# First-part index decode of query block 0: both key halves in one pass, with the softmax weight step moved after the next search round

A Trainium2 kernel in raw Bass, reviewed for correctness before it was run.

## The reference

~~~python
import math, functools
import jax, jax.numpy as jnp
from jax import lax
import numpy as np
D_MODEL = 1024
BATCH = 1
SEQ = 512
DEPTH = 1
DEC_BATCH = 1
DEC_SEQ = 64
PAST_LEN = 1024
CHUNK = 64
Q_BLOCK = 128
FOX_HEADS = D_MODEL // 128
FOX_DH = 64
DIFF_HEADS = D_MODEL // 256
DIFF_DH = 64
FOX_W = FOX_HEADS * FOX_DH
DIFF_W = DIFF_HEADS * 2 * DIFF_DH
MIX_W = FOX_W + DIFF_W
IN_W = 3 * FOX_W + FOX_HEADS + 3 * DIFF_W
REL_BUCKETS = 32
REL_MAX_DIST = 128
PEER_HEADS = 8
PEER_KEYS = 128
PEER_EXPERTS = PEER_KEYS * PEER_KEYS
PEER_QDIM = 256
PEER_TOPK = 16
PEER_BLOCK = 128
LN_EPS = 1e-5
NEG_INF = -1e30
DEEP_ALPHA = (2 * DEPTH) ** 0.25
DEEP_BETA = (8 * DEPTH) ** -0.25
kernel_name = "hybrid_fox_diffattn_peer_stream_step"
def _layer_norm(x, g, b):
    xf = x.astype(jnp.float32)
    mu = jnp.mean(xf, -1, keepdims=True)
    var = jnp.mean(jnp.square(xf - mu), -1, keepdims=True)
    return ((xf - mu) * lax.rsqrt(var + LN_EPS) * g.astype(jnp.float32) + b.astype(jnp.float32)).astype(x.dtype)
def _rms_norm(x, g):
    xf = x.astype(jnp.float32)
    return (xf * lax.rsqrt(jnp.mean(jnp.square(xf), -1, keepdims=True) + LN_EPS) * g.astype(jnp.float32)).astype(x.dtype)
def _rel_bucket(rel):
    half = REL_BUCKETS // 2
    max_exact = half // 2
    ret = jnp.where(rel > 0, half, 0)
    n = jnp.abs(rel)
    nf = jnp.maximum(n, 1).astype(jnp.float32)
    large = max_exact + (jnp.log(nf / max_exact) / math.log(REL_MAX_DIST / max_exact) * (half - max_exact)).astype(jnp.int32)
    large = jnp.minimum(large, half - 1)
    return ret + jnp.where(n < max_exact, n, large)
def _sweep(block_fn, n_q):
    qblk = min(Q_BLOCK, n_q)
    nblk = n_q // qblk
    out = lax.map(lambda i: block_fn(i * qblk, qblk), jnp.arange(nblk))
    out = jnp.moveaxis(out, 0, 1)
    return out.reshape(out.shape[0], n_q, *out.shape[3:])
def _fox_attend(q, k, v, d_q, d_k, q_off):
    pos_k = jnp.arange(k.shape[1])
    d_qT = jnp.swapaxes(d_q, 1, 2)
    d_kT = jnp.swapaxes(d_k, 1, 2)
    scale = FOX_DH ** -0.5
    def block(s, qblk):
        qb = lax.dynamic_slice_in_dim(q, s, qblk, 1)
        dqb = lax.dynamic_slice_in_dim(d_qT, s, qblk, 2)
        pos_q = q_off + s + jnp.arange(qblk)
        logits = jnp.einsum('bqhd,bkhd->bhqk', qb, k, preferred_element_type=jnp.float32) * scale
        logits = logits + (dqb[..., :, None] - d_kT[..., None, :])
        mask = pos_k[None, :] <= pos_q[:, None]
        p = jax.nn.softmax(jnp.where(mask, logits, NEG_INF), axis=-1)
        return jnp.einsum('bhqk,bkhd->bqhd', p.astype(v.dtype), v)
    return _sweep(block, q.shape[1])
def _diff_attend(q1, q2, k1, k2, v, lam, rel_table, q_off):
    pos_k = jnp.arange(k1.shape[1])
    scale = DIFF_DH ** -0.5
    def block(s, qblk):
        pos_q = q_off + s + jnp.arange(qblk)
        bias = jnp.moveaxis(rel_table[_rel_bucket(pos_k[None, :] - pos_q[:, None])], -1, 0).astype(jnp.float32)
        mask = (pos_k[None, :] // CHUNK) <= (pos_q[:, None] // CHUNK)
        def probs(qx, kx):
            qb = lax.dynamic_slice_in_dim(qx, s, qblk, 1)
            lg = jnp.einsum('bqhd,bkhd->bhqk', qb, kx, preferred_element_type=jnp.float32) * scale + bias
            return jax.nn.softmax(jnp.where(mask, lg, NEG_INF), axis=-1)
        w = probs(q1, k1) - lam * probs(q2, k2)
        return jnp.einsum('bhqk,bkhe->bqhe', w.astype(v.dtype), v)
    return _sweep(block, q1.shape[1])
def _token_mixers(x, past, layer_idx, w_in, b_f, lam_q1, lam_k1, lam_q2, lam_k2, subln_g, w_out, rel_table):
    B, T, _ = x.shape
    h = x @ w_in
    cuts = [FOX_W, 2 * FOX_W, 3 * FOX_W, 3 * FOX_W + FOX_HEADS,
            3 * FOX_W + FOX_HEADS + DIFF_W, 3 * FOX_W + FOX_HEADS + 2 * DIFF_W]
    fq, fk, fv, fg, dq, dk, dv = jnp.split(h, cuts, axis=-1)
    fq = fq.reshape(B, T, FOX_HEADS, FOX_DH)
    fk = fk.reshape(B, T, FOX_HEADS, FOX_DH)
    fv = fv.reshape(B, T, FOX_HEADS, FOX_DH)
    logf = jax.nn.log_sigmoid(fg.astype(jnp.float32) + b_f.astype(jnp.float32))
    dq = dq.reshape(B, T, DIFF_HEADS, 2, DIFF_DH)
    dk = dk.reshape(B, T, DIFF_HEADS, 2 * DIFF_DH)
    dv = dv.reshape(B, T, DIFF_HEADS, 2 * DIFF_DH)
    if past is None:
        fk_all, fv_all, logf_all, dk_all, dv_all = fk, fv, logf, dk, dv
    else:
        c_fk, c_fv, c_lf, c_dk, c_dv = past
        fk_all = jnp.concatenate([c_fk, fk], axis=1)
        fv_all = jnp.concatenate([c_fv, fv], axis=1)
        logf_all = jnp.concatenate([c_lf.astype(jnp.float32), logf], axis=1)
        dk_all = jnp.concatenate([c_dk, dk], axis=1)
        dv_all = jnp.concatenate([c_dv, dv], axis=1)
    P = fk_all.shape[1] - T
    d_cum = jnp.cumsum(logf_all, axis=1)
    fox = _fox_attend(fq, fk_all, fv_all, d_cum[:, P:], d_cum, P)
    lam_init = 0.8 - 0.6 * math.exp(-0.3 * layer_idx)
    lam = (jnp.exp(jnp.sum(lam_q1.astype(jnp.float32) * lam_k1.astype(jnp.float32)))
           - jnp.exp(jnp.sum(lam_q2.astype(jnp.float32) * lam_k2.astype(jnp.float32))) + lam_init)
    dk_all = dk_all.reshape(dk_all.shape[0], dk_all.shape[1], DIFF_HEADS, 2, DIFF_DH)
    diff = _diff_attend(dq[..., 0, :], dq[..., 1, :], dk_all[..., 0, :], dk_all[..., 1, :], dv_all, lam, rel_table, P)
    diff = _rms_norm(diff, subln_g) * (1.0 - lam_init)
    mixed = jnp.concatenate([fox.reshape(B, T, FOX_W), diff.reshape(B, T, DIFF_W)], axis=-1)
    return mixed @ w_out, (fk, fv, logf, dk, dv)
def _peer(x, w_pq, sub_keys, u_tab, v_tab):
    B, T, D = x.shape
    n = B * T
    pad = (-n) % PEER_BLOCK
    xb = jnp.pad(x.reshape(n, D), ((0, pad), (0, 0))).reshape(-1, PEER_BLOCK, D)
    def block(xs):
        q = (xs @ w_pq).reshape(PEER_BLOCK, PEER_HEADS, 2, PEER_QDIM // 2)
        sc = jnp.einsum('thpd,hpnd->thpn', q, sub_keys, preferred_element_type=jnp.float32)
        s, i = lax.top_k(sc, PEER_TOPK)
        cand = (s[:, :, 0, :, None] + s[:, :, 1, None, :]).reshape(PEER_BLOCK, PEER_HEADS, PEER_TOPK * PEER_TOPK)
        cidx = (i[:, :, 0, :, None] * PEER_KEYS + i[:, :, 1, None, :]).reshape(PEER_BLOCK, PEER_HEADS, PEER_TOPK * PEER_TOPK)
        top, sel = lax.top_k(cand, PEER_TOPK)
        eidx = jnp.take_along_axis(cidx, sel, axis=-1)
        g = jax.nn.softmax(top, axis=-1)
        hid = jnp.einsum('td,thkd->thk', xs, u_tab[eidx])
        a = (g * jax.nn.gelu(hid.astype(jnp.float32), approximate=False)).astype(xs.dtype)
        return jnp.einsum('thk,thkd->td', a, v_tab[eidx])
    y = lax.map(block, xb).reshape(-1, D)[:n]
    return y.reshape(B, T, D)
def _trunk(x, past, w_in, b_f, lam_q1, lam_k1, lam_q2, lam_k2, subln_g, w_out, rel_bias,
           ln1_g, ln1_b, ln2_g, ln2_b, peer_wq, peer_subkeys, peer_u, peer_v):
    rows = []
    for l in range(DEPTH):
        past_l = None if past is None else tuple(c[l] for c in past)
        attn, new = _token_mixers(x, past_l, l, w_in[l], b_f[l], lam_q1[l], lam_k1[l], lam_q2[l], lam_k2[l],
                                  subln_g[l], w_out[l], rel_bias)
        x = _layer_norm(DEEP_ALPHA * x + attn, ln1_g[l], ln1_b[l])
        x = _layer_norm(DEEP_ALPHA * x + _peer(x, peer_wq[l], peer_subkeys[l], peer_u[l], peer_v[l]), ln2_g[l], ln2_b[l])
        rows.append(new)
    stacked = [jnp.stack(r, axis=0) for r in zip(*rows)]
    return x, stacked
def setup_inputs(seed: int = 0) -> dict:
    key = jax.random.key(seed)
    ks = jax.random.split(key, 32)
    f32 = jnp.float32
    nrm = lambda k, shape, s=1.0: jax.random.normal(k, shape, f32) * s
    col_scale = jnp.concatenate([
        jnp.ones((2 * FOX_W,), f32), jnp.full((FOX_W,), DEEP_BETA, f32),
        jnp.ones((FOX_HEADS + 2 * DIFF_W,), f32), jnp.full((DIFF_W,), DEEP_BETA, f32)])
    return {
        "x_prompt": nrm(ks[0], (BATCH, SEQ, D_MODEL)),
        "x_sample": nrm(ks[1], (DEC_BATCH, DEC_SEQ, D_MODEL)),
        "cache_fox_k": nrm(ks[2], (DEPTH, DEC_BATCH, PAST_LEN, FOX_HEADS, FOX_DH)),
        "cache_fox_v": nrm(ks[3], (DEPTH, DEC_BATCH, PAST_LEN, FOX_HEADS, FOX_DH), DEEP_BETA),
        "cache_fox_logf": jax.nn.log_sigmoid(jax.random.uniform(ks[4], (DEPTH, DEC_BATCH, PAST_LEN, FOX_HEADS), f32, 1.0, 5.0)),
        "cache_diff_k": nrm(ks[5], (DEPTH, DEC_BATCH, PAST_LEN, DIFF_HEADS, 2 * DIFF_DH)),
        "cache_diff_v": nrm(ks[6], (DEPTH, DEC_BATCH, PAST_LEN, DIFF_HEADS, 2 * DIFF_DH), DEEP_BETA),
        "w_in": nrm(ks[7], (DEPTH, D_MODEL, IN_W), D_MODEL ** -0.5) * col_scale,
        "b_f": jax.random.uniform(ks[8], (DEPTH, FOX_HEADS), f32, 1.0, 4.0),
        "lam_q1": nrm(ks[9], (DEPTH, DIFF_DH), 0.1),
        "lam_k1": nrm(ks[10], (DEPTH, DIFF_DH), 0.1),
        "lam_q2": nrm(ks[11], (DEPTH, DIFF_DH), 0.1),
        "lam_k2": nrm(ks[12], (DEPTH, DIFF_DH), 0.1),
        "subln_g": 1.0 + nrm(ks[13], (DEPTH, 2 * DIFF_DH), 0.02),
        "w_out": nrm(ks[14], (DEPTH, MIX_W, D_MODEL), MIX_W ** -0.5 * DEEP_BETA),
        "rel_bias": nrm(ks[15], (REL_BUCKETS, DIFF_HEADS), 0.5),
        "ln1_g": 1.0 + nrm(ks[16], (DEPTH, D_MODEL), 0.02),
        "ln1_b": nrm(ks[17], (DEPTH, D_MODEL), 0.02),
        "ln2_g": 1.0 + nrm(ks[18], (DEPTH, D_MODEL), 0.02),
        "ln2_b": nrm(ks[19], (DEPTH, D_MODEL), 0.02),
        "peer_wq": nrm(ks[20], (DEPTH, D_MODEL, PEER_HEADS * PEER_QDIM), D_MODEL ** -0.5),
        "peer_subkeys": nrm(ks[21], (DEPTH, PEER_HEADS, 2, PEER_KEYS, PEER_QDIM // 2), (PEER_QDIM // 2) ** -0.5),
        "peer_u": nrm(ks[22], (DEPTH, PEER_EXPERTS, D_MODEL), D_MODEL ** -0.5),
        "peer_v": nrm(ks[23], (DEPTH, PEER_EXPERTS, D_MODEL), DEEP_BETA),
    }
def reference(x_prompt, x_sample, cache_fox_k, cache_fox_v, cache_fox_logf, cache_diff_k, cache_diff_v,
              w_in, b_f, lam_q1, lam_k1, lam_q2, lam_k2, subln_g, w_out, rel_bias,
              ln1_g, ln1_b, ln2_g, ln2_b, peer_wq, peer_subkeys, peer_u, peer_v):
    y_prompt, (p_fk, p_fv, p_lf, p_dk, p_dv) = _trunk(
        x_prompt, None, w_in, b_f, lam_q1, lam_k1, lam_q2, lam_k2, subln_g, w_out, rel_bias,
        ln1_g, ln1_b, ln2_g, ln2_b, peer_wq, peer_subkeys, peer_u, peer_v)
    y_sample, (s_fk, s_fv, s_lf, s_dk, s_dv) = _trunk(
        x_sample, (cache_fox_k, cache_fox_v, cache_fox_logf, cache_diff_k, cache_diff_v),
        w_in, b_f, lam_q1, lam_k1, lam_q2, lam_k2, subln_g, w_out, rel_bias,
        ln1_g, ln1_b, ln2_g, ln2_b, peer_wq, peer_subkeys, peer_u, peer_v)
    return (y_prompt, y_sample, p_fk, p_fv, p_lf, p_dk, p_dv, s_fk, s_fv, s_lf, s_dk, s_dv)
_drawn_inputs = setup_inputs
def setup_inputs(seed=0):
    import zlib
    import numpy as np
    out = dict(_drawn_inputs(seed))
    spreads = {}
    factors = {'cache_fox_logf': 12.473,
     'lam_q1': 3.017,
     'lam_k1': 4.803,
     'subln_g': 2.709,
     'ln2_g': 8.337,
     'ln2_b': 8.215,
     'cache_fox_k': 2.668}
    for name, (base, spread) in spreads.items():
        noise = np.random.default_rng([zlib.crc32(name.encode()), seed]).standard_normal(out[name].shape)
        drawn = base * np.exp(spread * noise) if base else spread * noise
        out[name] = __import__('jax').numpy.asarray(drawn.astype(out[name].dtype))
    for name, factor in factors.items():
        out[name] = (out[name] * factor).astype(out[name].dtype)
    return out
~~~

## The kernel before

This version passed the check below.

Parts that the change does not touch are left out, as marked.

~~~python
from contextlib import ExitStack
import math
import numpy as np
import concourse.bass as bass
from concourse import mybir
ALU = mybir.AluOpType
ACT = mybir.ActivationFunctionType
AX = mybir.AxisListType
F32 = mybir.dt.float32
U32 = mybir.dt.uint32
P = 128
D = 1024
KT = D // P
SEQ, DEC, PAST = 512, 64, 1024
NBP = SEQ // P
NB = NBP + 1
FOX_HEADS, DH = 8, 64
GROUPS = 8
MATS = 2 * GROUPS
SKEYS = PAST + P
QSCALE = DH ** -0.5
MASKED = -1e30 / QSCALE
HEADS, NKEYS, TOPK = 8, 128, 16
HALVES = 2 * HEADS
CAND = TOPK * TOPK
SLOTS = HEADS * TOPK
NEG_MAX = -3.0e38
EPS = 1e-5
ALPHA = 2.0 ** 0.25
LAM_INIT = 0.8 - 0.6 * math.exp(-0.3 * 0)
BUCKETS, MAX_DIST = 32, 128
REACH = PAST + P
FLEN = REACH + SEQ
TPL = 2 * SEQ - P
PROMPT_PART = (REACH - (SEQ - P) - (P - 1), TPL + P - 1, P)
NEAR = PAST - MAX_DIST
SAMPLE_PART = (NEAR + P - (DEC - 1), MAX_DIST + DEC + DEC - 1, DEC)
SETUP_ROWS = 4
FCH = FLEN // SETUP_ROWS
SMP = NBP
LAST = NB - 1
WRING = 5
HELD = 4
O_STEPS = 14
M_STEPS, PAIR_STEPS = 6, 21
H_STEPS, O0_STEPS = 6, 9
SHARED = 2
XN = 2 * P + DEC
XCOLS = {2: slice(0, P), 3: slice(P, 2 * P), SMP: slice(2 * P, XN)}
Q_OUT = {0: 4, 1: 8, 3: 10, SMP: 12}
K_OUT, V_OUT = {0: 2, 1: 4, SMP: 5}, {0: 2, 1: 4, SMP: 5}
D_DONE = {0: 1, 1: 2, 2: 3, 3: 3, SMP: 4}
SH_V, SH_ALL = 2, 2 + HALVES // 2
LEFT = (6, 7)
LEFT_PART = (6, 8)
W_ORDER = {0: tuple(range(6)), 1: LEFT + tuple(range(6)), 2: tuple(range(HEADS)), SMP: tuple(range(HEADS))}
W_BASE = (0, 6, 14, 22, 30)
def w_base(p):
    return W_BASE[min(p, 3)]
def w_steps(p):
    return len(W_ORDER[p]) + 2
def x_steps(p):
    return {0: 13, 1: 13, SHARED: 54, 3: 2, SMP: 6}[p]
def parts_of(p):
    return ((0, 1), (1, 3), (3, 6), LEFT_PART) if p == 0 else ((0, search_heads(p)),) if p == SMP else ((0, 1), (1, 4), (4, 8))
def search_heads(p):
    return HEADS // 2 if p == SMP else HEADS
def t_plan(p):
    plan, ends = [], {h1 - 1: n for n, (_, h1) in enumerate(parts_of(p))}
    nh = search_heads(p)
    rounds = [(r if r < nh else None, r - 1 if r else None) for r in range(nh + 1)]
    if p < SMP:
        rounds = [(0, None), (None, 0), (1, None)] + rounds[2:]
    if p == 0:
        rounds = rounds[:8 - 1] + [(None, 5), (6, None), (7, 6), (None, 7)]
    for r in rounds:
        plan += [("round", r, s) for s in range(4)]
        if r[1] in ends:
            plan += [("decode", ends[r[1]], s) for s in range(5)]
    return plan
def t0_marks():
    out = []
    for steps, lo, hi in ((4, -27.3, -27.0), (4, -26.9, -26.5), (5, -25.2, -24.8), (4, -24.5, -22.0), (4, -21.0, 2.0),
                          (4, 4.0, 7.0), (5, 7.0, 10.0), (17, 10.0, 34.0), (17, 69.5, 86.0)):
        out += [lo + (k + 0.5) * (hi - lo) / steps for k in range(steps)]
    return out
SEARCH = {1: ((13, 88, 106), (21, 106, 136), (21, 136, 176)),
          2: ((13, 211, 222), (21, 222, 250), (21, 250, 309)),
          3: ((13, 348, 359), (21, 359, 384), (21, 384, 434))}
def pair_marks(lo):
    return [lo + m for m in (0.5, 2.0, 3.5, 5.0, 6.5)] + [lo + 8.0 + 1.3 * c for c in range(KT)]\
        + [lo + m for m in (18.8, 20.0, 21.2, 23.2, 24.4, 26.4, 27.6, 28.6)]
def even(steps, lo, hi):
    return [lo + (k + 0.5) * (hi - lo) / steps for k in range(steps)]
def shared_marks(lo, hi):
    out, parts = [], ((2, 2.2), (16, 21.8), (2 * MATS, 36.2), (4, 2.8))
    at, unit = lo, (hi - lo) / sum(width for _, width in parts)
    for steps, width in parts:
        out += even(steps, at, at + unit * width)
        at += unit * width
    return out
PART_BASE = [sum(len(parts_of(q)) for q in range(p)) for p in range(NB + 1)]
def part_at(p, at):
    if p == SMP:
        return PART_BASE[NB]
    return PART_BASE[p] + 1 + next(n for n, (_, h1) in enumerate(parts_of(p)) if at < h1 * TOPK)
PART_STARTS = {(p, h0 * TOPK if p < SMP else 0) for p in range(NB) for h0, _ in parts_of(p)}
URING, VRING = 6, 6
GUESTS, GUEST_FROM, GUEST_TO = 2, 28, 86
V_GUESTS = 1
U_MORE, V_MORE = ((GUEST_FROM, GUESTS), (288, 1), (330, 6), (376, 2)), ((GUEST_FROM, V_GUESTS), (282, 3), (330, 4), (372, 3))
D_MORE = ((372, 8),)
GRP = 4
MARKS = 16
BY_GROUP = 384
DRING = 8
JSLOTS = NBP * SLOTS + DEC
U_LENT = 6
U_LAG, H_LAG = 3, 2
D_LAG = U_LAG + H_LAG + GRP - 1
V_LAG = D_LAG + 3
V_AT = V_LAG - U_LAG
J_STEPS = JSLOTS + V_LAG
def part_of(k):
    return min(k // SLOTS, NBP)
def on_tensor(k):
    p = part_of(k)
    at = k - p * SLOTS
# ... lines 129 to 136 left out
    if 156 <= k < 176 or 232 <= k < 268:
        return k % 6 != 5
    lo, hi = ((62, 66), (0, 0), (110, 128), (3, 94))[p]
    return lo <= at < hi or k % 3 != 2
X_PSUM = 384
PE_COUNT = [0]
for _k in range(JSLOTS):
    PE_COUNT.append(PE_COUNT[-1] + on_tensor(_k))
def ring_plan(count, first, more, guests=0):
    order, had, last, plan, n = list(range(first)), {}, {}, [], first
    more = dict(more)
    for k in range(count):
# ... lines 149 to 153 left out
        b = order.pop(0)
        order.append(b)
        plan.append((b, last.get(b), had.get(b, 0)))
        last[b], had[b] = k, had.get(b, 0) + 1
    return plan
U_PLAN = ring_plan(JSLOTS, URING, U_MORE, GUESTS)
V_PLAN = ring_plan(JSLOTS - U_LENT, VRING, V_MORE, V_GUESTS)
D_PLAN = ring_plan(PE_COUNT[JSLOTS], DRING, [(PE_COUNT[k], n) for k, n in D_MORE])
U_LAST, V_LAST = ({b: k for k, (b, _, _) in enumerate(plan)} for plan in (U_PLAN, V_PLAN))
U_GONE = max(U_LAST[URING + n] for n in range(GUESTS))
V_GONE = V_LAST[VRING]
LENT = [e for e in sorted(U_LAST.items(), key=lambda e: e[1]) if e[1] > U_GONE][:U_LENT]
U_BUFS, V_BUFS = (first + sum(n for _, n in more) for first, more in ((URING, U_MORE), (VRING, V_MORE)))
# ... lines 167 to 178 left out
BAND = 32
BIAS_ROW = SEQ + P - 1
T_ROUNDS = [mats(p) * len(rounds_of(p)) for p in range(NB)]
STAGES = {1: ((5, 26), (26, 54), (54, 65), (65, 81), (88, 176)),
# ... lines 183 to 185 left out
MID = {1: range(26, 50), 2: range(156, 188), 3: range(232, 256)}
def mid_slots(p):
    return MID[p]
MID_OF = {k: p for p in range(1, SMP) for k in mid_slots(p)}
X_AGAIN = range(260, 272)
COPIES = (259.5, 373.5, 410.5)
T_BASE = [sum(T_ROUNDS[:p]) for p in range(NB + 1)]
def spans():
    out = [("j", 0, J_STEPS, 0.0, float(J_STEPS))]
    for p in range(NB):
        if p == 0:
            x, a, o, w, t = (-100.0, -72.0), (-79.2, -45.0), (-45.0, -30.0), (-30.0, -22.0), (-27.3, 86.0)
            out.append(("h", 0, H_STEPS, -58.5, -46.0))
        else:
            x, a, o, w, t = STAGES[p]
            if p < SMP:
                out.append(("c", p, 1, MID[p].start, MID[p].start + 1.0))
        out += [("x", p, x_steps(p)) + x, ("a", p, a_steps(p)) + a, ("t", p, len(t_plan(p))) + t]
        if p == 3:
            out.append(("m", p, M_STEPS) + o)
        else:
            out += [("o", p, PAIR_STEPS if p == SMP else O_STEPS if p else O0_STEPS) + o, ("w", p, w_steps(p)) + w]
        end = float(min((p + 1) * SLOTS, JSLOTS) + V_LAG)
        late = 4.0 if p == SMP - 1 else 0.0
        out.append(("f", p, 1, end + 1.0 + late, end + 2.0 + late))
        rows, to = ((222.6, 231.0), (367.4, 374.6), (399.0, 410.0), (end + 4.0 + late, end + 14.0 + late), (end + 4.0, end + 7.0))[p]
        out.append(("n", p, 3, rows, to))
    out.append(("c", 0, 3, 0.0, 0.0))
    return out
def weave(lanes):
    marks = []
    for name, p, steps, lo, hi in spans():
        at = even(steps, lo, hi)
        if (name, p) == ("t", 0):
            at = t0_marks()
        elif name == "t" and p in SEARCH:
            at = [m for piece in SEARCH[p] for m in even(*piece)]
        elif (name, p) == ("c", 0):
            at = COPIES
        elif (name, p) == ("x", SHARED):
            at = shared_marks(lo, hi)
        elif (name, p) == ("o", SMP):
            at = pair_marks(lo)
        assert len(at) == steps
        marks += [(m, name, p) for m in at]
    live = {}
# ... lines 232 to 238 left out
EARLY = 14
EARLY_AT = {("wo", 4): 6, ("wo", 5): 1, ("wo", 6): 1, ("wo", 7): 1, ("wq", 0): 1, ("wq", 1): 1, ("wq", 2): 1, ("wq", 3): 1, ("wq", 4): 1}
# ... lines 241 to 256 left out
STREAM = [(p,) + t for p in range(NB) for t in x_tiles(p) + y_tiles(p)]
WHERE = {t: n for n, t in enumerate(STREAM)}
def build(nc, a, o, scr):
    with ExitStack() as ctx:
        def sb(name, shape, dt=F32):
            return ctx.enter_context(nc.sbuf_tensor(name, shape, dt))
        def sem(name):
            return ctx.enter_context(nc.semaphore(name))
# ... lines 265 to 274 left out
        q_pad = sb("q_pad", [P, GROUPS, 2, P])
        sub_k = sb("sub_k", [P, HALVES, NKEYS])
        x1 = [sb(f"x1_{n}", [P, D]) for n in range(3)]
        y_acc = [sb(f"y_acc{n}", [P, D]) for n in range(2)]
# ... lines 279 to 299 left out
        d_neg = sb("d_neg", [P, SKEYS])
        sc = sb("sc", [P, HALVES, NKEYS])
        sc_flat = sc[:, :, :].rearrange("p h n -> p (h n)")
        xT_s = sc[:, 0:KT, :]
        sc_s = q_pad[:, 0:GROUPS // 2, :, :].rearrange("p g h q -> p (g h) q")
        sc_s_flat = sc_s.rearrange("p h n -> p (h n)")
        sc_left = vS[:, 3, 0:2 * len(LEFT) * NKEYS].rearrange("p (h n) -> p h n", n=NKEYS)
        sc_left_flat = vS[:, 3, 0:2 * len(LEFT) * NKEYS]
        lam_v = x1[0][:, 0:4 * DH].rearrange("p (c n) -> p c n", n=DH)
        NK = PAST + DEC
# ... lines 310 to 337 left out
        subln = sb("subln", [P, P])
        iota16 = sb("iota16", [P, TOPK])
        cand = sb("cand", [P, CAND])
        cand2 = sb("cand2", [P, CAND])
        work = sb("work", [P, 2, NKEYS])
        top_v = sb("top_v", [P, HALVES, TOPK])
        top_i = sb("top_i", [P, HALVES, TOPK], U32)
        best_v = sb("best_v", [P, HEADS, TOPK])
        best_i = sb("best_i", [P, HEADS, TOPK], U32)
        pick = sb("pick", [P, 2, SLOTS], U32)
        rowid = sb("rowid", [P, 2, SLOTS])
        g_next = sb("g_next", [P, SLOTS])
        idx = [sb(f"idx{n}", [P, SLOTS], U32) for n in range(2)]
        g = [sb(f"g{n}", [P, SLOTS]) for n in range(2)]
        neg_max = sb("neg_max", [P, MATS])
        row_sum = sb("row_sum", [P, MATS])
        row_inv = sb("row_inv", [P, MATS])
        sum8 = sb("sum8", [P, 2, HEADS])
        stats = sb("stats", [P, 2, 6])
        mv = sb("mv", [P, 2])
# ... lines 358 to 376 left out
        acc = ctx.enter_context(nc.psum_tensor("acc", [P, D], F32))
        mixer = ctx.enter_context(nc.psum_tensor("mixer", [P, 6 * 512], F32))
# ... lines 379 to 539 left out
        def x_sync(sp, p):
            if p < SMP:
                wait(sp, wo_done, KT * p)
                if p == 2:
                    sp.wait_ge(qh_done, 2 * (w_base(1) + len(LEFT)))
                sp.dma_start(xT[:, :, :].rearrange("p c q -> p (c q)"), a["xT"][p * P:(p + 1) * P, :]).then_inc(xT_in, 16)
            if p == 3:
# ... lines 547 to 549 left out
            for kind, i in x_tiles(p):
                load(sp, p, kind, i)
                if p == SHARED and (kind, i) == ("wv", 7):
                    sp.wait_ge(sc_done, w_base(SHARED))
                    for b, cols in XCOLS.items():
                        src = a["xT"][b * P:(b + 1) * P, :].rearrange("p (c q) -> p c q", q=P)
                        sp.dma_start(xs[:, :, cols], src[:, :, 0:cols.stop - cols.start]).then_inc(xs_in, 16)
                if p == 0 and (kind, i) == ("qk", 0):
                    sp.dma_start(wg[:, :, :].rearrange("p c n -> p (c n)"), a["w_g"]).then_inc(s_const, 16)
# ... lines 559 to 573 left out
        def stores(sp, p):
# ... lines 575 to 589 left out
            if p >= SHARED:
                cols = XCOLS[p]
                sp.dma_start(ldst[:, 0:cols.stop - cols.start], lf_wait[:, cols]).then_inc(out_lf[p % 2], 16)
            else:
                sp.dma_start(ldst, logf[:, p, :]).then_inc(out_lf[p % 2], 16)
# ... lines 595 to 1102 left out
        def shared_scalar(act):
            for t in range(x_steps(SHARED)):
# ... lines 1105 to 1113 left out
                if t in (11, 19):
# ... lines 1115 to 1118 left out
                    nc.scalar.copy(vS[:, 2:4, cols], mixer[:, at:at + 2 * 512].rearrange("p (b n) -> p b n", n=512))
                    nc.scalar.copy(v_wait[:, cols], mixer[0:DEC, at + 2 * 512:at + 3 * 512]).then_inc(shared_out, 1)
                n = (t - 23) // 4
                if t % 4 == 3 and 0 <= n < MATS // 2:
# ... lines 1123 to 1126 left out
                    if n < 4:
                        for half in range(2):
                            r = slice(half * DH, (half + 1) * DH)
                            nc.scalar.copy(q_pad[r, 2 * n:2 * n + 2, half, :], two[r, :, XCOLS[2]])
                        nc.scalar.copy(q_wait[:, 2 * n:2 * n + 2, :], two[:, :, P:XN]).then_inc(shared_out, 1)
                    else:
                        nc.scalar.copy(kT[:, 2 * n - 8:2 * n - 6, 2 * P:4 * P], two[:, :, 0:2 * P])
                        nc.scalar.copy(k_wait[:, 2 * n - 8:2 * n - 6, :], two[:, :, XCOLS[SMP]]).then_inc(shared_out, 1)
                yield
        def placed_scalar(act, p):
            frames = DEC if p == SMP else P
            for t in range(x_steps(p)):
                if t == 0:
                    act.wait_ge(shared_out, SH_ALL)
                    act.wait_ge(s_done, MATS * p)
                    for half in range(2):
                        r = slice(half * DH, (half + 1) * DH)
                        to = slice((1 - half) * DEC, (2 - half) * DEC) if p == SMP else slice(0, P)
                        own = slice(P, P + DEC) if p == SMP else slice(0, P)
                        nc.scalar.copy(q_pad[r, :, half, to], q_wait[r, :, own]).then_inc(q_out, 1)
                if p == SMP and t == 1:
                    keys_gone(act)
# ... lines 1149 to 1344 left out
        def w_scalar(act, p):
            n, order = w_base(p), W_ORDER[p]
            cols = P + DEC if p == SMP else P
            def query(at):
                if 0 <= at < len(order):
# ... lines 1350 to 1352 left out
                    wide = 4 * P if p == 1 and order[at] in LEFT else 2 * cols
                    nc.scalar.copy(qh[at % 2][:, 0:wide], ps_o[:, at % 2, 0:wide]).then_inc(qh_out, 1)
            def score(at):
                if 0 <= at < len(order) and (p, at) != (0, 0):
# ... lines 1357 to 1375 left out
        def t_scalar(act, p):
            for kind, n, s in t_plan(p):
                if (kind, s) == ("decode", 0):
                    act.wait_ge(top_done, PART_BASE[p] + n + 1)
                    h0, h1 = parts_of(p)[n]
                    nc.scalar.activation(g_next[:, h0 * TOPK:h1 * TOPK], best_v[:, h0:h1, :].rearrange("p h k -> p (h k)"),
# ... lines 1382 to 1472 left out
        def shared_vector(dve, chain):
            link = chain.link
            z, na, e, u, l, t5 = gx
            for t in range(x_steps(SHARED)):
# ... lines 1477 to 1486 left out
                if t == 16:
                    dve.wait_ge(gate_u, SHARED + 1)
                    dve.wait_ge(gate_l, SHARED + 1)
                    link(nc.vector.tensor_scalar(u, u, -1.0, None, ALU.add))
                    link(nc.vector.tensor_scalar(na, u, 0.0, None, ALU.is_equal))
                    link(nc.vector.tensor_scalar(u, u, 1e-30, None, ALU.max))
                    link(nc.vector.reciprocal(t5, u))
                if t == 18:
                    link(nc.vector.tensor_tensor(l, l, t5, ALU.mult))
                    link(nc.vector.tensor_tensor(l, l, na, ALU.add))
                    link(nc.vector.tensor_tensor(l, l, e, ALU.mult))
                    nc.vector.scalar_tensor_tensor(lf_wait, z, 0.0, l, ALU.min, ALU.subtract).then_inc(logf_done, 1)
                if t == 20:
                    dve.wait_ge(logf_done, SHARED + 1)
# ... lines 1501 to 1506 left out
        def sample_forget(dve, chain):
            link = chain.link
            dd = d_neg[32:32 + FOX_HEADS, :]
            for t in range(x_steps(SMP)):
# ... lines 1511 to 1517 left out
                if t == 4:
                    keys_gone(dve)
                    nc.vector.tensor_copy(pairs.rearrange("p g (h q) -> p (g h) q", q=DEC),
                                          ident[32:32 + FOX_HEADS, 32:32 + FOX_HEADS].unsqueeze(2).broadcast_to([FOX_HEADS, FOX_HEADS, DEC]))
                    nc.vector.tensor_scalar(dd[:, 0:PAST + DEC], dd[:, 0:PAST + DEC], -1.0 / QSCALE, None, ALU.mult).then_inc(d_done, 1)
                yield
        def x_vector(dve, p, chain):
            if p >= SHARED:
                if p == SHARED:
                    yield from shared_vector(dve, chain)
                elif p == SMP:
                    yield from sample_forget(dve, chain)
                else:
# ... lines 1531 to 1536 left out
            for t in range(x_steps(p)):
# ... lines 1538 to 1548 left out
                if t == 5:
                    dve.wait_ge(gate_u, p + 1)
                    dve.wait_ge(gate_l, p + 1)
                    link(nc.vector.tensor_scalar(u, u, -1.0, None, ALU.add))
                    link(nc.vector.tensor_scalar(na, u, 0.0, None, ALU.is_equal))
                    link(nc.vector.tensor_scalar(u, u, 1e-30, None, ALU.max))
                    link(nc.vector.reciprocal(t5, u))
                if t == 7:
                    link(nc.vector.tensor_tensor(l, l, t5, ALU.mult))
                    link(nc.vector.tensor_tensor(l, l, na, ALU.add))
                    link(nc.vector.tensor_tensor(l, l, e, ALU.mult))
                    nc.vector.scalar_tensor_tensor(lf_row, z, 0.0, l, ALU.min, ALU.subtract).then_inc(logf_done, 1)
                if t == 9:
                    dve.wait_ge(logf_done, p + 1)
# ... lines 1563 to 1653 left out
        def o0_vector(dve, chain):
            link, mixed = chain.link, x1[0]
            for t in range(O0_STEPS):
                if t == 0:
# ... lines 1658 to 1660 left out
                    link(nc.vector.tensor_tensor(y_sq, df, df, ALU.mult))
                    nc.vector.tensor_reduce(ms4[:, 0, :], y_sq.rearrange("p (h n) -> p h n", h=4), AX.X, ALU.add).then_inc(rms_v, 1)
                    dve.wait_ge(rms_r, 1)
                    link(nc.vector.reciprocal(ms4[:, 2, :], ms4[:, 1, :]))
                    d4 = mixed[:, 512:D].rearrange("p (h n) -> p h n", h=4)
                    link(nc.vector.tensor_tensor(d4, d4, ms4[:, 2, :].unsqueeze(2).broadcast_to([P, 4, P]), ALU.mult))
                    nc.vector.tensor_tensor(d4, d4, subln[:, :].unsqueeze(1).broadcast_to([P, 4, P]), ALU.mult).then_inc(mix_done, 1)
                if t == 3:
                    for hf in range(2):
# ... lines 1670 to 1673 left out
                if t == 5:
                    dve.wait_ge(ln_v, 1)
                    for hf in range(2):
# ... lines 1677 to 1679 left out
                        last = nc.vector.scalar_tensor_tensor(mixed[:, c], acc_p[hf], mv[:, 0:1], gain0[:, c],
                                                              ALU.subtract, ALU.mult)
                        if hf == 0:
                            dve.wait_ge(ln_r, 1)
# ... lines 1684 to 1690 left out
        def mix_norm(dve, p, chain, t):
# ... lines 1692 to 1694 left out
            if t == 0:
# ... lines 1696 to 1702 left out
                link(nc.vector.tensor_tensor(y_sq[r, :], df, df, ALU.mult))
                nc.vector.tensor_reduce(ms4[r, 0, :], y_sq[r, :].rearrange("p (h n) -> p h n", h=4), AX.X, ALU.add).then_inc(rms_v, 1)
            else:
                dve.wait_ge(rms_r, p + 1)
                link(nc.vector.reciprocal(ms4[r, 2, :], ms4[r, 1, :]))
                d4 = mixed[r, 512:D].rearrange("p (h n) -> p h n", h=4)
                link(nc.vector.tensor_tensor(d4, d4, ms4[r, 2, :].unsqueeze(2).broadcast_to([frames, 4, P]), ALU.mult))
                nc.vector.tensor_tensor(d4, d4, subln[r, :].unsqueeze(1).broadcast_to([frames, 4, P]), ALU.mult).then_inc(mix_done, 1)
        def m_vector(dve, p, chain):
            for t in range(M_STEPS):
# ... lines 1713 to 1715 left out
        def o_vector(dve, p, chain):
            link, mixed = chain.link, x1[p % 3]
            for t in range(O_STEPS):
# ... lines 1719 to 1726 left out
                if t == 9:
                    dve.wait_ge(ln_r, p + 1)
                    link(nc.vector.reciprocal(rstd[:, 1:2], rstd[:, 0:1]))
                    nc.vector.tensor_scalar(mixed[:, :], ps_o2, mv[:, 0:1], rstd[:, 1:2], ALU.subtract, ALU.mult).then_inc(attn_read, 1)
                    dve.wait_ge(attn_read, p)
                    dve.wait_ge(ln1_row, 2 * p + 1)
# ... lines 1733 to 1737 left out
        def pair_vector(dve, chain):
            link, m3, ms = chain.link, x1[3 % 3], x1[SMP % 3]
            for t in range(PAIR_STEPS):
# ... lines 1741 to 1750 left out
                if t == 15:
# ... lines 1752 to 1754 left out
                    link(nc.vector.reciprocal(rstd_s[:, 1:2], rstd_s[:, 0:1]))
                    nc.vector.tensor_scalar(m3[:, :], ps_o2, mv[:, 0:1], rstd[:, 1:2], ALU.subtract, ALU.mult).then_inc(attn_read, 1)
                    for hf in range(2):
                        last = nc.vector.tensor_scalar(ms[:, hf * 512:(hf + 1) * 512], acc_s[hf], mv_s[:, 0:1], rstd_s[:, 1:2],
                                                       ALU.subtract, ALU.mult)
                    link(last)
                    dve.wait_ge(attn_read, 3)
# ... lines 1762 to 1769 left out
        def t_vector(dve, p, chain):
            link = chain.link
            own, own_flat = (sc_s, sc_s_flat) if p == SMP else (sc, sc_flat)
            tv = top_v[:, :, :].rearrange("p (h a) k -> p h a k", a=2)
            ti = top_i[:, :, :].rearrange("p (h a) k -> p h a k", a=2)
            c3 = cand[:, :].rearrange("p (i j) -> p i j", j=TOPK)
            g3 = g_next[:, :].rearrange("p (h k) -> p h k", k=TOPK)
            flat = best_i[:, :, :].rearrange("p h k -> p (h k)")
            def last_eight(h):
                return nc.vector.max_index(best_i[:, h, 8:16], best_v[:, h, 8:16], cand2[:, :])
            def search(heads, s):
                r, h = heads
                halves = (2 * r, 2 * r + 1) if r is not None else ()
                src = {n: own[:, n, :] for n in halves}
                if p == 0 and r in LEFT:
                    src = {n: sc_left[:, n - 2 * LEFT[0], :] for n in halves}
                if p == 0 and r == 0:
                    src = {n: ps_s[:, n * P:(n + 1) * P] for n in halves}
                if s == 0:
                    for n in halves:
                        if p == 0 and r == 0:
                            dve.wait_ge(sc_done, 1)
                        elif p == 0 and r in LEFT:
                            dve.wait_ge(sc_out, w_base(1) + W_ORDER[1].index(r) + 1)
                        else:
                            dve.wait_ge(sc_out, w_base(p) + W_ORDER[SMP if p == 3 else p].index(r) + 1 + HEADS - search_heads(p))
                        last = nc.vector.max(top_v[:, n, 0:8], src[n])
                    if h is not None:
                        if h and all(h1 != h for _, h1 in parts_of(p)):
                            last_eight(h - 1)
                        last = nc.vector.tensor_tensor(c3, tv[:, h, 0, :].unsqueeze(2).broadcast_to([P, TOPK, TOPK]),
                                                       tv[:, h, 1, :].unsqueeze(1).broadcast_to([P, TOPK, TOPK]), ALU.add)
                elif s == 1:
                    for n in halves:
                        nc.vector.max_index(top_i[:, n, 0:8], top_v[:, n, 0:8], src[n])
                        last = nc.vector.match_replace(work[:, n % 2, :], top_v[:, n, 0:8], src[n], NEG_MAX)
                    if h is not None:
                        last = nc.vector.max(best_v[:, h, 0:8], cand[:, :])
                elif s == 2:
                    for n in halves:
                        last = nc.vector.max(top_v[:, n, 8:16], work[:, n % 2, :])
                    if h is not None:
                        nc.vector.max_index(best_i[:, h, 0:8], best_v[:, h, 0:8], cand[:, :])
                        last = nc.vector.match_replace(cand2[:, :], best_v[:, h, 0:8], cand[:, :], NEG_MAX)
                else:
                    for n in halves:
                        last = nc.vector.max_index(top_i[:, n, 8:16], top_v[:, n, 8:16], work[:, n % 2, :])
                        if (p, r, n) == (0, 0, 0):
                            last.then_inc(sc_out, 1)
                    if h is not None:
                        last = nc.vector.max(best_v[:, h, 8:16], cand2[:, :])
                link(last)
            def decode(n, s):
                h0, h1 = parts_of(p)[n]
                nh = h1 - h0
                cols = slice(h0 * TOPK, h1 * TOPK)
                oh = sc_left_flat if p == 0 and h0 in LEFT else own_flat[:, h0 * CAND:h1 * CAND]
                oh3 = oh.rearrange("p (s j) -> p s j", j=TOPK)
                oh4 = oh.rearrange("p (h s j) -> p h s j", s=TOPK, j=TOPK)
                r, to = slice(0, P), cols
                def same(half):
                    link(nc.vector.tensor_tensor(oh3, pick[:, half, cols].unsqueeze(2).broadcast_to([P, nh * TOPK, TOPK]),
                                                 iota16[:, :].unsqueeze(1).broadcast_to([P, nh * TOPK, TOPK]), ALU.is_equal))
                def number(half):
                    link(nc.vector.tensor_tensor(oh4, oh4, ti[:, h0:h1, half, :].unsqueeze(2).broadcast_to([P, nh, TOPK, TOPK]),
                                                 ALU.mult))
                if s == 0:
                    last_eight(h1 - 1)
                    link(nc.vector.tensor_copy(sum8[:, 0, h0:h1], best_v[:, h0:h1, 0]))
                    nc.vector.tensor_scalar(pick[:, 0, cols], flat[:, cols], 4, None, ALU.logical_shift_right)
                    link(nc.vector.tensor_scalar(pick[:, 1, cols], flat[:, cols], TOPK - 1, None, ALU.bitwise_and))
                    nc.vector.tensor_tensor(best_v[:, h0:h1, :], best_v[:, h0:h1, :],
                                            sum8[:, 0, h0:h1].unsqueeze(2).broadcast_to([P, nh, TOPK]), ALU.subtract)\
                        .then_inc(top_done, 1)
                elif s == 1:
                    same(0)
                    number(0)
                elif s == 2:
                    link(nc.vector.tensor_reduce(rowid[:, 0, cols], oh3, AX.X, ALU.add))
                    same(1)
                elif s == 3:
                    number(1)
                    link(nc.vector.tensor_reduce(rowid[:, 1, cols], oh3, AX.X, ALU.add))
                    nc.vector.scalar_tensor_tensor(idx[p % 2][r, to], rowid[r, 0, cols], float(NKEYS), rowid[r, 1, cols],
                                                   ALU.mult, ALU.add).then_inc(idx_done, 1)
                else:
                    dve.wait_ge(gexp_done, PART_BASE[p] + n + 1)
                    link(nc.vector.tensor_reduce(sum8[:, 0, h0:h1], g3[:, h0:h1, :], AX.X, ALU.add))
                    link(nc.vector.reciprocal(sum8[:, 1, h0:h1], sum8[:, 0, h0:h1]))
                    nc.vector.tensor_tensor(g[p % 2][r, to].rearrange("p (h k) -> p h k", k=TOPK), g3[r, h0:h1, :],
                                            sum8[r, 1, h0:h1].unsqueeze(2).broadcast_to([r.stop - r.start, nh, TOPK]),
                                            ALU.mult).then_inc(pick_done, 1)
                    dve.wait_ge(pick_done, PART_BASE[p] + n + 1)
            for kind, n, s in t_plan(p):
                if kind == "round":
                    search(n, s)
                else:
                    decode(n, s)
                yield
        def j_vector(dve, _):
            for j in range(J_STEPS):
                k = j - U_LAG
                if 0 <= k < JSLOTS:
                    p = part_of(k)
                    if k == p * SLOTS:
                        dve.wait_ge(x1_done, p + 1)
                    if k % GRP == 0 and k >= MARKS:
                        dve.wait_ge(gelu_done, (k - MARKS) // GRP + 1)
                    b, _, nth = U_PLAN[k]
                    dve.wait_ge(u_in[b], 16 * (nth + 1))
                    u, x = u_buf[b], x1[p % 3][:, :]
                    if k in MID_OF:
# ... lines 1882 to 1895 left out
                if v >= 0 and not on_tensor(v):
# ... lines 1897 to 1900 left out
                    if first and p == SMP:
                        dve.wait_ge(out_y[(SMP - 1) % 2], 32)
                    elif first:
                        dve.wait_ge(acc_made, p + 1)
                    else:
# ... lines 1906 to 1910 left out
                    if first and p == SMP:
                        nc.vector.tensor_scalar(y[:, :], v_buf[b], by, None, ALU.mult).then_inc(vD_used, 1)
                    elif v == JSLOTS - 1:
                        for hf in range(2):
                            c = slice(hf * 512, (hf + 1) * 512)
# ... lines 1916 to 1937 left out
        def n_vector(dve, p, chain):
# ... lines 1939 to 1947 left out
            for hf in range(2):
                c = slice(hf * 512, (hf + 1) * 512)
                was, by = (acc_s[hf], gain_s[:, c]) if p == SMP else (y[:, c], gain[:, c])
                link(nc.vector.scalar_tensor_tensor(y[:, c], was, mv2[:, n, 0:1], by, ALU.subtract, ALU.mult))
            dve.wait_ge(ln2_r, p + 1)
            link(nc.vector.reciprocal(rstd2[:, n, 1:2], rstd2[:, n, 0:1]))
# ... lines 1954 to 1961 left out
        def gather(pool, table, k):
# ... lines 1963 to 1965 left out
            if table == "peer_u":
                if (p, at) in PART_STARTS:
                    pool.wait_ge(idx_done, part_at(p, at))
                buf, landed_, own = u_buf[b], u_in[b], b < URING
                if before is not None:
# ... lines 1971 to 1977 left out
            if table == "peer_v" and b >= V_BUFS:
                pool.wait_ge(u_used, LENT[b - V_BUFS][1] + 1)
            elif before is None and not own:
                first, more = (URING, U_MORE) if table == "peer_u" else (VRING, V_MORE)
                if b < first + more[0][1]:
                    pool.wait_ge(qk_done, MATS + EARLY)
                elif b < first + more[0][1] + more[1][1]:
                    pool.wait_ge(q_out, Q_OUT[SMP])
                    pool.wait_ge(k_out, K_OUT[SMP])
                    pool.wait_ge(v_out, V_OUT[SMP])
                    pool.wait_ge(d_done, D_DONE[SMP])
                elif b < first + more[0][1] + more[1][1] + more[2][1]:
                    pool.wait_ge(o_done, a_end(SMP))
                else:
                    pool.wait_ge(qh_done, 2 * W_BASE[SMP])
            pool.indirect_dma_start(buf, None, a[table],
                                    bass.IndirectOffsetOnAxis(ap=idx[p % 2][:, at:at + 1], axis=0)).then_inc(landed_, 16)
        block = ctx.enter_context(nc.Block())
        @block.sync
# ... lines 1997 to 2014 left out
        def _(pool):
# ... lines 2016 to 2019 left out
            nc.gpsimd.memset(smask_tile[:, PAST:PAST + DEC], 0.0)
            nc.gpsimd.iota(iota16[:, :], [[1, TOPK]], 0, 0, allow_small_or_imprecise_dtypes=True)
            nc.gpsimd.memset(smask_tile[:, PAST + DEC:SKEYS], MASKED).then_inc(s_made, 1)
            pool.wait_ge(s_made, 1)
# ... lines 2024 to 2086 left out
        def _(dve):
# ... lines 2088 to 2099 left out
            far = ident[0:BUCKETS, BUCKETS // 2 - 1:BUCKETS // 2]
            nc.vector.tensor_scalar(onehot_r, onehot_r, far, None, ALU.subtract).then_inc(s_far, 1)
            dve.wait_ge(s_lame, 1)
            chain.link(nc.vector.tensor_tensor(lam_s[:, 4:5], lam_s[:, 3:4], lam_s[:, 2:3], ALU.subtract))
            chain.link(nc.vector.tensor_scalar(lam_s[:, 5:6], lam_s[:, 4:5], LAM_INIT, None, ALU.subtract))
            dve.wait_ge(s_zero, 1)
            def o_lane(p):
# ... lines 2107 to 2112 left out
def _bucket(rel):
    half, exact = BUCKETS // 2, BUCKETS // 4
    n = abs(rel)
    steps = sum(n ** (half - exact) >= exact ** (half - exact) * (MAX_DIST // exact) ** k for k in range(1, half - exact))
    return (half if rel > 0 else 0) + (n if n < exact else exact + steps)
def kernel(**inputs):
    import concourse.bacc as bacc
# ... lines 2120 to 2132 left out
    arrays = {
# ... lines 2134 to 2139 left out
        "w_pq": tiled(x["peer_wq"][0]),
        "sub_k": x["peer_subkeys"][0].reshape(HALVES, NKEYS, P).transpose(2, 0, 1).reshape(P, HALVES * NKEYS),
        "ln": np.stack([x[k][0] for k in ("ln1_g", "ln1_b", "ln2_g", "ln2_b")]),
        "lam": np.broadcast_to(np.concatenate([x[k][0] for k in ("lam_q1", "lam_k1", "lam_q2", "lam_k2")]), (P, 4 * DH)),
        "subln": np.broadcast_to(x["subln_g"][0], (P, P)),
        "rel": x["rel_bias"],
        "onehot": np.array([[r == _bucket(i - REACH) for i in range(FLEN)] for r in range(BUCKETS)], np.float32),
# ... lines 2147 to 2156 left out
    ins = {k: nc.dram_tensor(f"in_{k}", v.shape, mybir.dt.from_np(v.dtype), kind="ExternalInput").ap()
           for k, v in arrays.items()}
    o = {k: nc.dram_tensor(f"out_{k}", s, F32, kind="ExternalOutput").ap() for k, s in outs.items()}
    scr = {k: nc.dram_tensor(f"scr_{k}", s, F32, kind="Internal").ap()
# ... lines 2161 to 2168 left out
    for rows, t in ((slice(0, SEQ), SEQ), (slice(SEQ, SEQ + DEC), DEC)):
        out.append([k[rows, :512].reshape(1, 1, t, 8, DH), v[rows, :512].reshape(1, 1, t, 8, DH),
                    lf[rows].reshape(1, 1, t, 8), k[rows, 512:].reshape(1, 1, t, 4, P), v[rows, 512:].reshape(1, 1, t, 4, P)])
    return (y[None, :SEQ], y[None, SEQ:SEQ + DEC], *out[0], *out[1])
~~~

## The change

The first gather of the kernel waits for the expert numbers of head 0 of block 0, so this decode sits on the critical path. The change handles both sub-key halves together: one compare, one multiply and one reduce over a `[P, 2, 16, 16]` scratch view, in place of a pass per half. `idx_done` is raised before the subtraction that feeds the exponential. The final normalisation of the weights is put off until after the search round of head 1, so that Vector does not sit waiting for Scalar's exponential.

~~~diff
--- before.py
+++ after.py
@@ -75,13 +75,15 @@
         rounds = rounds[:8 - 1] + [(None, 5), (6, None), (7, 6), (None, 7)]
     for r in rounds:
         plan += [("round", r, s) for s in range(4)]
         if r[1] in ends:
-            plan += [("decode", ends[r[1]], s) for s in range(5)]
+            plan += [("decode", ends[r[1]], s) for s in range(4 if (p, r[1]) == (0, 0) else 5)]
+        if (p, r) == (0, (1, None)):
+            plan.append(("decode", 0, 4))
     return plan
 def t0_marks():
     out = []
-    for steps, lo, hi in ((4, -27.3, -27.0), (4, -26.9, -26.5), (5, -25.2, -24.8), (4, -24.5, -22.0), (4, -21.0, 2.0),
+    for steps, lo, hi in ((4, -27.3, -27.0), (4, -26.9, -26.5), (4, -25.2, -24.8), (4, -24.5, -22.0), (1, -21.9, -21.5), (4, -21.0, 2.0),
                           (4, 4.0, 7.0), (5, 7.0, 10.0), (17, 10.0, 34.0), (17, 69.5, 86.0)):
         out += [lo + (k + 0.5) * (hi - lo) / steps for k in range(steps)]
     return out
 SEARCH = {1: ((13, 88, 106), (21, 106, 136), (21, 136, 176)),
@@ -1832,9 +1834,31 @@
                                                  iota16[:, :].unsqueeze(1).broadcast_to([P, nh * TOPK, TOPK]), ALU.is_equal))
                 def number(half):
                     link(nc.vector.tensor_tensor(oh4, oh4, ti[:, h0:h1, half, :].unsqueeze(2).broadcast_to([P, nh, TOPK, TOPK]),
                                                  ALU.mult))
-                if s == 0:
+                def spread():
+                    link(nc.vector.tensor_copy(sum8[:, 0, h0:h1], best_v[:, h0:h1, 0]))
+                    nc.vector.tensor_tensor(best_v[:, h0:h1, :], best_v[:, h0:h1, :],
+                                            sum8[:, 0, h0:h1].unsqueeze(2).broadcast_to([P, nh, TOPK]), ALU.subtract)\
+                        .then_inc(top_done, 1)
+                if (p, n) == (0, 0) and s < 4:
+                    two = sc_flat[:, 2 * LEFT[0] * NKEYS:HALVES * NKEYS].rearrange("p (a s j) -> p a s j", s=TOPK, j=TOPK)
+                    wide = [P, 2, TOPK, TOPK]
+                    if s == 0:
+                        link(last_eight(0))
+                        nc.vector.tensor_scalar(pick[:, 0, cols], flat[:, cols], 4, None, ALU.logical_shift_right)
+                        link(nc.vector.tensor_scalar(pick[:, 1, cols], flat[:, cols], TOPK - 1, None, ALU.bitwise_and))
+                    elif s == 1:
+                        link(nc.vector.tensor_tensor(two, pick[:, :, cols].unsqueeze(3).broadcast_to(wide),
+                                                     iota16[:, :].unsqueeze(1).unsqueeze(1).broadcast_to(wide), ALU.is_equal))
+                    elif s == 2:
+                        link(nc.vector.tensor_tensor(two, two, ti[:, 0, :, :].unsqueeze(2).broadcast_to(wide), ALU.mult))
+                        link(nc.vector.tensor_reduce(rowid[:, :, cols], two, AX.X, ALU.add))
+                    else:
+                        nc.vector.scalar_tensor_tensor(idx[0][r, to], rowid[r, 0, cols], float(NKEYS), rowid[r, 1, cols],
+                                                       ALU.mult, ALU.add).then_inc(idx_done, 1)
+                        spread()
+                elif s == 0:
                     last_eight(h1 - 1)
                     link(nc.vector.tensor_copy(sum8[:, 0, h0:h1], best_v[:, h0:h1, 0]))
                     nc.vector.tensor_scalar(pick[:, 0, cols], flat[:, cols], 4, None, ALU.logical_shift_right)
                     link(nc.vector.tensor_scalar(pick[:, 1, cols], flat[:, cols], TOPK - 1, None, ALU.bitwise_and))
~~~

## The check

The check is the build for the chip, then a run in the instruction-level simulator with its race detector on. The run must end, and the outputs must be finite and agree with the reference within bounds. The ways it can end:

A. it passes
B. a data race: two accesses to the same memory (SBUF, PSUM or DRAM) that nothing orders, a PSUM bank conflict among them
C. a semaphore race: a wait that different increments can meet, or an increment or clear that is not ordered with a wait and can change what the wait sees
D. deadlock or hang: instructions wait on each other for ever, whether the build finds the cycle, the simulator stops, or the run times out
E. NaN or inf turns up in an output or on the way
F. wrong values: finite, but they differ from the reference by more than the check allows
G. a read of memory that was never written or still holds another tile's data, or an access out of bounds
H. the build refuses the kernel: no space, an operand or instruction that the hardware rules do not allow, or a check of the builder such as low-precision accumulation
I. the chip stops the program with an error

## The review, before the run

**Plan against marks.** For p = 0 the plan is now 4 (round 0), 4 (round None,0), 4 (decode 0, s 0 to 3), 4 (round 1,None), 1 (decode 0, s 4), 4, 4, 5, 17, 17, which is 64 steps. `t0_marks` lists 4, 4, 4, 4, 1, 4, 4, 5, 17, 17, also 64, in the same order. The test `(p, r[1]) == (0, 0)` leaves every other block at five decode steps. `t_scalar` walks the same plan and acts only on `("decode", 0)`, so it stays in step.

**Semaphore counts.** For part 0, `idx_done` and `top_done` each rise once in s 3, and `pick_done` rises once in s 4, through the old `else` branch. Parts still rise in order, so `part_at` and the waits `PART_BASE[p] + n + 1` keep their meaning.

**Deadlock.** Scalar now blocks at mark about -25.15 until Vector reaches s 3. Vector's s 0 to 3 wait only on its own links. The "w" steps fall at -25.5 and -24.5, so no step of that lane lies between. The round for head 1 then needs `sc_out` ≥ 2, which Scalar supplies without needing `pick_done`. Step s 4 waits for `gexp_done` ≥ 1, and the exponential needs only `top_done`. There is no cycle.

**Scratch `two`.** This place deserves the least trust. It is `sc_flat[:, 1536:2048]`, 512 floats, exactly 2·16·16, and covers the score rows of heads 6 and 7.
- `W_ORDER[0]` is heads 0 to 5, so block 0 never places scores there. Its heads 6 and 7 go to `sc_left`.
- The visible alias `xT_s` is `sc[:, 0:KT]`, rows 0 to 7, so it does not overlap rows 12 to 15.
- The next visible use is Scalar's copy of block 1's scores around mark 65. Scalar has by then passed `act.wait_ge(top_done, ...)` for part 0. `spread()` raises that after the linked reduce, so the reuse is ordered.
- Earlier setup users, if any, sit in lines not shown. Vector's wait on `sc_done` ≥ 1 and its LN and RMS waits order it after TensorE's and Scalar's earlier work.

**Same-engine order on Vector.** `link(last_eight(0))` precedes the reads of `best_i`. The second `pick` write is linked, as before. Compare, multiply and reduce are each linked, so `rowid` is settled before `idx`. The `sum8` copy is linked before the subtraction. The Trainium skill's Vector engine page warns that same-engine read-after-write needs a semaphore; each new dependency has one.

**Moved step s 4.** The round (1, None) writes `top_v` and `top_i` rows 2 and 3 and `work` only, because `h` is None. It does not touch `best_v[:, 0]`, `g_next[:, 0:16]` or `sum8`. Scalar may read `best_v` during it. `cand2`, read by `last_eight(0)`, is not written again until round (2, 1), s 2. That round skips `last_eight(0)` because part 0 ends at head 1.

**Shapes and values.** `pick[:, :, cols].unsqueeze(3)` has free strides 128, 1, 0. The iota view has 0, 0, 1. `ti[:, 0, :, :].unsqueeze(2)` has 16, 0, 1. Each has three free dimensions, the form that `number` already uses with several heads. Summing `two[a, s, j]` over j gives `top_i[2·0 + a, pick[a, s]]`, which matches the old per-half result. The reduce over X takes `[P, 2, 16, 16]` to `[P, 2, 16]`, into `rowid` with stride 128. The mix of U32 and F32 operands is as before. All 512 scratch elements are written before they are read.

**Remaining doubt.** An alias of `sc` in the hidden allocations could still hold live data at mark -25. The builder could also object to the four-dimensional reduce.

Chances: A 89%, B 4%, C 1%, D 2%, E 0.5%, F 1.5%, G 0.5%, H 1.4%, I 0.1%.

Forecast: A.

## The result

The version passed the check. It also gave the right result on a Trainium2 chip.

## An earlier try

An earlier version of this change failed with a data race:

~~~text
RaceCondition: Single-core race (core 0)
READ(best_i) without proper synchronization with prior op WRITE(best_i) which is DVE instruction #113, but this READ is only synchronized with DVE instructions through #112.
Prior Instruction I-12579 : DVE MaxIndex wait:S[dve_link]>=32 out=[dt.uint32@best_i_set+8:[[128, 128], [1, 8]]] in=[dt.float32@best_v_set+8:[[128, 128], [1, 8]], dt.float32@cand2_set:[[256, 128], [1, 256]]] 
Current Instruction I-12580 : DVE TensorScalarPtr out=[dt.uint32@pick_set:[[256, 128], [1, 16]]] in=[dt.uint32@best_i_set:[[128, 128], [1, 16]], 4] op0=AluOpType.logical_shift_right reverse0=False op1=AluOpType.bypass reverse1=False apply_transpose=False is_tensor_scalar_addr=False is_scalar_tensor_tensor=False is_tensor_tensor_scan=False negate_second_output=False 
~~~

From that version to this one:

~~~diff
--- before.py
+++ after.py
@@ -1838,19 +1838,19 @@
                 def spread():
                     link(nc.vector.tensor_copy(sum8[:, 0, h0:h1], best_v[:, h0:h1, 0]))
                     nc.vector.tensor_tensor(best_v[:, h0:h1, :], best_v[:, h0:h1, :],
                                             sum8[:, 0, h0:h1].unsqueeze(2).broadcast_to([P, nh, TOPK]), ALU.subtract)\
                         .then_inc(top_done, 1)
                 if (p, n) == (0, 0) and s < 4:
                     two = sc_flat[:, 2 * LEFT[0] * NKEYS:HALVES * NKEYS].rearrange("p (a s j) -> p a s j", s=TOPK, j=TOPK)
                     wide = [P, 2, TOPK, TOPK]
                     if s == 0:
-                        last_eight(0)
+                        link(last_eight(0))
                         nc.vector.tensor_scalar(pick[:, 0, cols], flat[:, cols], 4, None, ALU.logical_shift_right)
                         link(nc.vector.tensor_scalar(pick[:, 1, cols], flat[:, cols], TOPK - 1, None, ALU.bitwise_and))
                     elif s == 1:
                         link(nc.vector.tensor_tensor(two, pick[:, :, cols].unsqueeze(3).broadcast_to(wide),
                                                      iota16[:, :].unsqueeze(1).unsqueeze(1).broadcast_to(wide), ALU.is_equal))
                     elif s == 2:
                         link(nc.vector.tensor_tensor(two, two, ti[:, 0, :, :].unsqueeze(2).broadcast_to(wide), ALU.mult))
                         link(nc.vector.tensor_reduce(rowid[:, :, cols], two, AX.X, ALU.add))
                     else:
~~~

## Which parts matter

Each of these was run through the same check:

- the change without its part at lines 79 to 79 (from `plan += [("decode", ends[r[1]], s) for s in range(5)]`) of the kernel before: passed the check
- the change without its part at lines 83 to 83 (from `for steps, lo, hi in ((4, -27.3, -27.0), (4, -26.9, -26.5), (5, -25.2,`) of the kernel before: passed the check
- the change without its part at lines 1836 to 1836 (from `if s == 0:`) of the kernel before: passed the check

## Why

**The link on the late maximum.** `last_eight(0)` writes `best_i[:, 0, 8:16]`, and the first `pick` shift reads `best_i[:, 0, 0:16]`. In the old `s == 0` branch `last_eight(h1 - 1)` carries no link of its own. The next line there is `link(nc.vector.tensor_copy(sum8[:, 0, h0:h1], best_v[:, h0:h1, 0]))`, so the wait on that later instruction covered the index write as well.

The change moves the copy into `spread()`, which runs in step 3, and so removes that cover. The earlier try shows the effect. The MaxIndex into `best_i_set+8` is instruction #113, and the shift that reads `best_i_set` is "only synchronized with DVE instructions through #112". `link(last_eight(0))` puts the order back, and the try and this version differ in that line alone. The body of `chain.link` is not shown. The report fits a wait by Vector on its own completions.

**The rest of the Vector chain.** The second `pick` write, the compare, the multiply and the reduce are each linked, so every reader finds its input settled. In `spread()` the `sum8` copy is linked before the subtraction reads it. Dropping one of these links should give the same kind of race (not run).

**The scratch.** `two` needs 2·16·16 = 512 floats per partition. `sc_flat[:, 2 * LEFT[0] * NKEYS:HALVES * NKEYS]` is 1536 to 2048, which is rows 12 to 15. `W_ORDER[0]` stops at head 5, and block 0's heads 6 and 7 are searched in `sc_left`. No score of block 0 lies there.

The old scratch, `own_flat[:, 0:256]`, was rows 0 and 1. Doubling it in place would have covered rows 2 and 3, where the round of head 1 finds its scores (not run). Scalar refills rows 12 to 15 for block 1 only after its part 0 wait on `top_done`, and `spread()` raises that after the linked reduce.

**The plan and the marks.** The new plan has 4+4+4+4+1+4+4+5+17+17 = 64 steps. The old marks have 4+4+5+4+4+4+5+17+17 = 64. Either list therefore satisfies `assert len(at) == steps` with either plan, and the order of steps comes from the plan.

This is why the runs without the part at line 79 and without the part at line 83 both pass. In the first, step 4 directly follows step 3. In the second, only the positions shift.

**Step 4 after the round.** With `r` = (1, None) the round writes `top_v` and `top_i` rows 2 and 3 and `work`. It leaves `best_v[:, 0]`, `g_next` and `sum8` alone. Step 4 overwrites `sum8[:, 0, 0:1]` only after `gexp_done`, which Scalar's exponential raises after `top_done`.

The run without the part at line 1836 keeps the old decode body under the split plan and passes. The split thus passes the check on its own.

**Counts.** `idx_done`, `top_done` and `pick_done` each rise once for part 0, in part order, so the waits through `part_at` and `PART_BASE` still fit. Scalar now waits for `top_done` until step 3, and Vector's decode steps 0 to 3 of that part do not wait on Scalar.

**Not settled.** The runs show that no single part is needed for a correct result. They give no time, so nothing shows that the first gather starts earlier. Any further alias of `sc` in the lines left out is closed only by the runs: the race detector, the comparison of values and the chip.

## On a chip

This version also gave the right result on a Trainium2 chip, so the values are confirmed on both sides. The Trainium skill's page "VectorE: DVE Perf Modes" reports stale reads on silicon between two consecutive Vector instructions with no semaphore. One right chip run alone would therefore not prove the ordering; that rests on the links in the code and on the race detector.

## The review in hindsight

The forecast was right. The deciding step was "`link(last_eight(0))` precedes the reads of `best_i`", which is exactly the place where the earlier try raced. The scratch range, the 64-step count and the Scalar wait on `top_done` were worked out with numbers, and the result bears them out.

One point was left shallow. The review did not ask why this call is linked here when `last_eight(h1 - 1)` in the old branch is not. The answer stands in the printed code: the linked `sum8` copy used to come between the call and the `pick` shift, and the change takes it away. The earlier try shows that the change does not pass without this link. The review gave the least trust to `two`; it had ordered the printed uses, and its doubt about hidden aliases could not be settled from the printed code.

## What to carry to other kernels

When an instruction is moved out of a chain, check whether its wait also covered an earlier instruction with no wait of its own. The moved instruction need not touch the data in question; here a copy of `best_v` had been ordering a write of `best_i`. On Vector, program order alone does not make the next instruction see a result, so list again every read that follows an unlinked write. When a scratch view is doubled, work out its new range against the rows that are still to be read and the rows that other engines fill at that moment.
